# Reordered down-projection units in the dense FFN loop on the tensor engine, and a later split of one early MoE weight unit on the scalar and vector engines

A Trainium2 kernel in raw Bass, reviewed for correctness before it was run.

## The reference

~~~python
import math
import jax, jax.numpy as jnp
from jax import lax
import numpy as np
D_MODEL = 1024
BATCH = 1
SEQ = 256
DEPTH = 2
N_MIXERS = 2
N_GDN_LAYERS = (DEPTH + 1) // 2
N_SB_LAYERS = DEPTH // 2
GDN_HEAD_DIM = 128
GDN_QK_HEADS = D_MODEL // 128
GDN_V_HEADS = 2 * GDN_QK_HEADS
GDN_KEY_DIM = GDN_QK_HEADS * GDN_HEAD_DIM
GDN_VAL_DIM = GDN_V_HEADS * GDN_HEAD_DIM
GDN_CONV_K = 4
GDN_CONV_DIM = 2 * GDN_KEY_DIM + GDN_VAL_DIM
GDN_IN_DIM = GDN_CONV_DIM + GDN_VAL_DIM + 2 * GDN_V_HEADS
GDN_CHUNK = 64
SB_HEAD_DIM = 128
SB_HEADS = D_MODEL // SB_HEAD_DIM
SB_DIM = SB_HEADS * SB_HEAD_DIM
SB_BLOCK = 128
FF_DIM = 7 * D_MODEL // 2
N_EXPERTS = 8
TOP_K = 2
DEEPNORM_ALPHA = (2.0 * DEPTH) ** 0.25
DEEPNORM_BETA = (8.0 * DEPTH) ** -0.25
LN_EPS = 1e-5
RMS_EPS = 1e-6
kernel_name = 'hybrid_gdn_stickbreak_moe_deepnorm'
def layer_norm(x, g, b):
    xf = x.astype(jnp.float32)
    mu = xf.mean(-1, keepdims=True)
    var = jnp.square(xf - mu).mean(-1, keepdims=True)
    y = (xf - mu) * lax.rsqrt(var + LN_EPS) * g.astype(jnp.float32) + b.astype(jnp.float32)
    return y.astype(x.dtype)
def l2norm(x):
    xf = x.astype(jnp.float32)
    return xf * lax.rsqrt(jnp.sum(xf * xf, -1, keepdims=True) + RMS_EPS)
def causal_short_conv(x, w):
    K = w.shape[0]
    S = x.shape[1]
    xp = jnp.pad(x, ((0, 0), (K - 1, 0), (0, 0)))
    y = w[0] * xp[:, 0:S]
    for j in range(1, K):
        y = y + w[j] * xp[:, j:j + S]
    return jax.nn.silu(y)
def chunk_gated_delta_rule(q, k, v, g, beta):
    B, H, S, dk = q.shape
    dv = v.shape[-1]
    C = GDN_CHUNK
    N = S // C
    q = q * (dk ** -0.5)
    qc = q.reshape(B, H, N, C, dk)
    kc = k.reshape(B, H, N, C, dk)
    vc = v.reshape(B, H, N, C, dv)
    bc = beta.reshape(B, H, N, C)
    gcum = jnp.cumsum(g.reshape(B, H, N, C), axis=-1)
    tri = jnp.tril(jnp.ones((C, C), dtype=bool))
    strict = jnp.tril(jnp.ones((C, C), dtype=bool), -1)
    diff = gcum[..., :, None] - gcum[..., None, :]
    decay = jnp.where(tri, jnp.exp(jnp.where(tri, diff, 0.0)), 0.0)
    kb = kc * bc[..., None]
    L = jnp.where(strict, jnp.einsum('bhnid,bhnjd->bhnij', kb, kc) * decay, 0.0)
    eye = jnp.eye(C, dtype=jnp.float32)
    T = lax.linalg.triangular_solve(eye + L, jnp.broadcast_to(eye, L.shape),
                                    left_side=True, lower=True, unit_diagonal=True)
    u = jnp.einsum('bhnij,bhnjd->bhnid', T, vc * bc[..., None])
    w = jnp.einsum('bhnij,bhnjd->bhnid', T, kb * jnp.exp(gcum)[..., None])
    intra = jnp.where(tri, jnp.einsum('bhnid,bhnjd->bhnij', qc, kc) * decay, 0.0)
    def step(state, inp):
        q_i, k_i, u_i, w_i, g_i, a_i = inp
        v_new = u_i - jnp.einsum('bhcd,bhde->bhce', w_i, state)
        o = (jnp.einsum('bhcd,bhde->bhce', q_i * jnp.exp(g_i)[..., None], state)
             + jnp.einsum('bhij,bhje->bhie', a_i, v_new))
        g_last = g_i[..., -1]
        k_dec = k_i * jnp.exp(g_last[..., None] - g_i)[..., None]
        state = state * jnp.exp(g_last)[..., None, None] + jnp.einsum('bhcd,bhce->bhde', k_dec, v_new)
        return state, o
    xs = (qc, kc, u, w, gcum, intra)
    xs = tuple(jnp.moveaxis(a, 2, 0) for a in xs)
    state0 = jnp.zeros((B, H, dk, dv), jnp.float32)
    _, o = lax.scan(step, state0, xs)
    return jnp.moveaxis(o, 0, 2).reshape(B, H, S, dv)
def gated_deltanet(x, w_in, conv_w, a_log, dt_bias, norm_w, w_out):
    B, S, _ = x.shape
    proj = x @ w_in
    o1 = GDN_CONV_DIM
    o2 = o1 + GDN_VAL_DIM
    o3 = o2 + GDN_V_HEADS
    qkv, z, b, a = proj[..., :o1], proj[..., o1:o2], proj[..., o2:o3], proj[..., o3:]
    qkv = causal_short_conv(qkv, conv_w)
    q = qkv[..., :GDN_KEY_DIM].reshape(B, S, GDN_QK_HEADS, GDN_HEAD_DIM)
    k = qkv[..., GDN_KEY_DIM:2 * GDN_KEY_DIM].reshape(B, S, GDN_QK_HEADS, GDN_HEAD_DIM)
    v = qkv[..., 2 * GDN_KEY_DIM:].reshape(B, S, GDN_V_HEADS, GDN_HEAD_DIM).astype(jnp.float32)
    rep = GDN_V_HEADS // GDN_QK_HEADS
    q = jnp.repeat(l2norm(q), rep, axis=2)
    k = jnp.repeat(l2norm(k), rep, axis=2)
    beta = jax.nn.sigmoid(b.astype(jnp.float32))
    g = -jnp.exp(a_log.astype(jnp.float32)) * jax.nn.softplus(a.astype(jnp.float32) + dt_bias.astype(jnp.float32))
    to_bhs = lambda t: jnp.swapaxes(t, 1, 2)
    o = chunk_gated_delta_rule(to_bhs(q), to_bhs(k), to_bhs(v), to_bhs(g), to_bhs(beta))
    o = jnp.swapaxes(o, 1, 2)
    o = o * lax.rsqrt(jnp.mean(o * o, -1, keepdims=True) + RMS_EPS) * norm_w.astype(jnp.float32)
    o = o * jax.nn.silu(z.reshape(B, S, GDN_V_HEADS, GDN_HEAD_DIM).astype(jnp.float32))
    return o.reshape(B, S, GDN_VAL_DIM).astype(x.dtype) @ w_out
def stick_breaking_attention(x, w_in, w_out):
    B, S, _ = x.shape
    proj = x @ w_in
    heads = lambda t: t.reshape(B, S, SB_HEADS, SB_HEAD_DIM).transpose(0, 2, 1, 3)
    q = heads(proj[..., :SB_DIM])
    k = heads(proj[..., SB_DIM:2 * SB_DIM])
    v = heads(proj[..., 2 * SB_DIM:])
    scale = SB_HEAD_DIM ** -0.5
    outs = []
    for i in range(S // SB_BLOCK):
        lo, hi = i * SB_BLOCK, (i + 1) * SB_BLOCK
        z = jnp.einsum('bhtd,bhsd->bhts', q[:, :, lo:hi], k[:, :, :hi]).astype(jnp.float32) * scale
        t_pos = lo + jnp.arange(SB_BLOCK)[:, None]
        s_pos = jnp.arange(hi)[None, :]
        causal = s_pos < t_pos
        log_keep = jnp.where(causal, jax.nn.log_sigmoid(-z), 0.0)
        later = lax.cumsum(log_keep, axis=3, reverse=True) - log_keep
        attn = jnp.where(causal, jnp.exp(jax.nn.log_sigmoid(z) + later), 0.0)
        outs.append(jnp.einsum('bhts,bhsd->bhtd', attn.astype(v.dtype), v[:, :, :hi]))
    o = jnp.concatenate(outs, axis=2)
    return o.transpose(0, 2, 1, 3).reshape(B, S, SB_DIM) @ w_out
def swiglu(x, w_gate, w_up, w_down):
    return (jax.nn.silu(x @ w_gate) * (x @ w_up)) @ w_down
def moe_swiglu(x, router, w_gate, w_up, w_down):
    B, S, D = x.shape
    xt = x.reshape(-1, D)
    logits = (xt @ router).astype(jnp.float32)
    top_val, top_idx = lax.top_k(logits, TOP_K)
    gates = jax.nn.softmax(top_val, axis=-1)
    combine = jnp.sum(jax.nn.one_hot(top_idx, N_EXPERTS, dtype=jnp.float32) * gates[..., None], axis=1)
    combine = combine.astype(x.dtype)
    y = jnp.zeros_like(xt)
    for e in range(N_EXPERTS):
        y = y + combine[:, e:e + 1] * swiglu(xt, w_gate[e], w_up[e], w_down[e])
    return y.reshape(B, S, D)
def setup_inputs(seed: int = 0) -> dict:
    key = jax.random.key(seed)
    ks = jax.random.split(key, 20)
    f32 = jnp.float32
    def nrm(k, shape, scale):
        return jax.random.normal(k, shape, f32) * scale
    x = nrm(ks[0], (BATCH, SEQ, D_MODEL), 1.0)
    gdn_cols = jnp.ones((GDN_IN_DIM,), f32).at[2 * GDN_KEY_DIM:GDN_CONV_DIM].set(DEEPNORM_BETA)
    gdn_w_in = nrm(ks[1], (N_GDN_LAYERS, D_MODEL, GDN_IN_DIM), D_MODEL ** -0.5) * gdn_cols
    gdn_conv_w = nrm(ks[2], (N_GDN_LAYERS, GDN_CONV_K, GDN_CONV_DIM), GDN_CONV_K ** -0.5)
    gdn_a_log = jnp.log(jax.random.uniform(ks[3], (N_GDN_LAYERS, GDN_V_HEADS), f32, 1.0, 16.0))
    dt = jnp.exp(jax.random.uniform(ks[4], (N_GDN_LAYERS, GDN_V_HEADS), f32, math.log(1e-3), math.log(1e-1)))
    gdn_dt_bias = dt + jnp.log(-jnp.expm1(-dt))
    gdn_norm_w = 1.0 + nrm(ks[5], (N_GDN_LAYERS, GDN_HEAD_DIM), 0.02)
    gdn_w_out = nrm(ks[6], (N_GDN_LAYERS, GDN_VAL_DIM, D_MODEL), GDN_VAL_DIM ** -0.5 * DEEPNORM_BETA)
    sb_cols = jnp.ones((3 * SB_DIM,), f32).at[2 * SB_DIM:].set(DEEPNORM_BETA)
    sb_w_in = nrm(ks[7], (N_SB_LAYERS, D_MODEL, 3 * SB_DIM), D_MODEL ** -0.5) * sb_cols
    sb_w_out = nrm(ks[8], (N_SB_LAYERS, SB_DIM, D_MODEL), SB_DIM ** -0.5 * DEEPNORM_BETA)
    ffn_w_gate = nrm(ks[9], (N_GDN_LAYERS, D_MODEL, FF_DIM), D_MODEL ** -0.5)
    ffn_w_up = nrm(ks[10], (N_GDN_LAYERS, D_MODEL, FF_DIM), D_MODEL ** -0.5)
    ffn_w_down = nrm(ks[11], (N_GDN_LAYERS, FF_DIM, D_MODEL), FF_DIM ** -0.5 * DEEPNORM_BETA)
    moe_router = nrm(ks[12], (N_SB_LAYERS, D_MODEL, N_EXPERTS), D_MODEL ** -0.5)
    moe_w_gate = nrm(ks[13], (N_SB_LAYERS, N_EXPERTS, D_MODEL, FF_DIM), D_MODEL ** -0.5)
    moe_w_up = nrm(ks[14], (N_SB_LAYERS, N_EXPERTS, D_MODEL, FF_DIM), D_MODEL ** -0.5)
    moe_w_down = nrm(ks[15], (N_SB_LAYERS, N_EXPERTS, FF_DIM, D_MODEL), FF_DIM ** -0.5 * DEEPNORM_BETA)
    ln_g = 1.0 + nrm(ks[16], (DEPTH, 2, D_MODEL), 0.02)
    ln_b = nrm(ks[17], (DEPTH, 2, D_MODEL), 0.02)
    return {'x': x, 'gdn_w_in': gdn_w_in, 'gdn_conv_w': gdn_conv_w, 'gdn_a_log': gdn_a_log,
            'gdn_dt_bias': gdn_dt_bias, 'gdn_norm_w': gdn_norm_w, 'gdn_w_out': gdn_w_out,
            'sb_w_in': sb_w_in, 'sb_w_out': sb_w_out,
            'ffn_w_gate': ffn_w_gate, 'ffn_w_up': ffn_w_up, 'ffn_w_down': ffn_w_down,
            'moe_router': moe_router, 'moe_w_gate': moe_w_gate, 'moe_w_up': moe_w_up,
            'moe_w_down': moe_w_down, 'ln_g': ln_g, 'ln_b': ln_b}
def reference(x, gdn_w_in, gdn_conv_w, gdn_a_log, gdn_dt_bias, gdn_norm_w, gdn_w_out,
              sb_w_in, sb_w_out, ffn_w_gate, ffn_w_up, ffn_w_down,
              moe_router, moe_w_gate, moe_w_up, moe_w_down, ln_g, ln_b):
    h = x
    for i in range(DEPTH):
        j = i // N_MIXERS
        if i % N_MIXERS == 0:
            mix = gated_deltanet(h, gdn_w_in[j], gdn_conv_w[j], gdn_a_log[j], gdn_dt_bias[j],
                                 gdn_norm_w[j], gdn_w_out[j])
        else:
            mix = stick_breaking_attention(h, sb_w_in[j], sb_w_out[j])
        h = layer_norm(DEEPNORM_ALPHA * h + mix, ln_g[i, 0], ln_b[i, 0])
        if i % 2 == 0:
            ff = swiglu(h, ffn_w_gate[j], ffn_w_up[j], ffn_w_down[j])
        else:
            ff = moe_swiglu(h, moe_router[j], moe_w_gate[j], moe_w_up[j], moe_w_down[j])
        h = layer_norm(DEEPNORM_ALPHA * h + ff, ln_g[i, 1], ln_b[i, 1])
    return h
_drawn_inputs = setup_inputs
def setup_inputs(seed=0):
    import zlib
    import numpy as np
    out = dict(_drawn_inputs(seed))
    spreads = {}
    factors = {'gdn_norm_w': 6.827}
    for name, (base, spread) in spreads.items():
        noise = np.random.default_rng([zlib.crc32(name.encode()), seed]).standard_normal(out[name].shape)
        drawn = base * np.exp(spread * noise) if base else spread * noise
        out[name] = __import__('jax').numpy.asarray(drawn.astype(out[name].dtype))
    for name, factor in factors.items():
        out[name] = (out[name] * factor).astype(out[name].dtype)
    return out
~~~

## The kernel before

This version passed the check below.

Parts that the change does not touch are left out, as marked.

~~~python
from contextlib import ExitStack
import concourse.bass as bass
from concourse import mybir
ALU = mybir.AluOpType
ACT = mybir.ActivationFunctionType
AX_X = mybir.AxisListType.X
F32 = mybir.dt.float32
F32R = mybir.dt.float32r
I32 = mybir.dt.int32
ds = bass.ds
P = 128
SEQ = 256
NT = SEQ // P
D = 1024
KD = D // P
QK = 8
VH = 16
HPG = 4
QPG = HPG // 2
NG = VH // HPG
GROUPS = NG * NT
CONV_DIM = 4096
Z0 = CONV_DIM
BA0 = CONV_DIM + VH * P
FF = 3584
FC = FF // 512
NE = 8
TOPK = 2
SBH = 8
MAX_OVER = 3
ROUNDS = NE + MAX_OVER + 1
ALPHA = 4.0 ** 0.25
LN_EPS = 1e-5
RMS_EPS = 1e-6
SCALE = float(P) ** -0.5
RAW = 6
GRAW = 4
SPLIT = 3
DEEP = 6
CREDIT = 6
UNIT = 2048
A_UNITS = 24
OUT_UNITS = 8
FFN_UNITS = 6 * FC
SBIN_UNITS = 12
SBOUT_UNITS = 4
U_OUT = A_UNITS
U_FFN = U_OUT + OUT_UNITS
U_SBIN = U_FFN + FFN_UNITS
U_SBOUT = U_SBIN + SBIN_UNITS
U_MOE = U_SBOUT + SBOUT_UNITS
CHUNKS = [("k", 0), ("k", 1), ("q", 0), ("z", 0), ("q", 1), ("z", 1), ("v", 0), ("v", 1), ("v", 2), ("v", 3), ("z", 2), ("z", 3)]
CHUNK_COL = {"q": 0, "k": QK * P, "v": 2 * QK * P, "z": Z0}
CHUNK_BANK = [0, 2, 0, 2, 0, 2, 0, 2, 0, 2, 0, 0]
CONVS = [c for c, (kind, _) in enumerate(CHUNKS) if kind != "z"]
ZS = [c for c, (kind, _) in enumerate(CHUNKS) if kind == "z"]
PASSES = [(0, 0), (1, 0), (0, 1), (1, 1)]
SUB = 32
SB_BANK = [0, 4, 2, 6]
MIX_BANK = [4, 5, 2, 3]
SB_CHUNKS = [(2, 0), (0, 0), (1, 0), (0, 1), (1, 1), (2, 1)]
CST_IDENT = 2
CST = 15
SMALL = 16 * 6
# ... lines 65 to 72 left out
def hybrid_trunk(nc, x, gdn_w_in, gdn_conv_w, gdn_a_log, gdn_dt_bias, gdn_norm_w, gdn_w_out,
                 sb_w_in, sb_w_out, ffn_w_gate, ffn_w_up, ffn_w_down,
                 moe_router, moe_w_gate, moe_w_up, moe_w_down, ln_g, ln_b, out):
    with ExitStack() as ctx:
        def sb(name, shape, dt=F32, where=ctx):
            return where.enter_context(nc.sbuf_tensor(name, shape, dt))
        def sem(name):
            return ctx.enter_context(nc.semaphore(name))
# ... lines 81 to 83 left out
        X = sb("X", [P, NT, D])
        cst = sb("cst", [P, 7, P])
        IDENT, LE, GT, LT, NGE, ONES, NONES = (cst[:, i, :] for i in range(7))
# ... lines 87 to 97 left out
        ps = ctx.enter_context(nc.psum_tensor("ps", [P, 8, 512], F32))
# ... lines 99 to 152 left out
        hs0 = sb("hs0", [P, NT, 512], F32, deep_units)
        hTh0 = sb("hTh0", [P, NT, 4, P], F32R, deep_units)
        hTl0 = sb("hTl0", [P, NT, 4, P], F32R, deep_units)
        deep_units.close()
        fs = ExitStack()
# ... lines 158 to 197 left out
        by_slot = nc.dram_tensor("by_slot", (ROUNDS * P, D), F32, kind="Internal").ap()
        meta_by_slot = nc.dram_tensor("meta_by_slot", (ROUNDS * P, 2), F32, kind="Internal").ap()
# ... lines 200 to 241 left out
        y_done, y_last = sem("y_done"), sem("y_last")
        names = ("t", "s", "hh", "h", "hl")
        dense = {n: sem("dense_" + n) for n in names}
        moe = {n: sem("moe_" + n) for n in names}
# ... lines 246 to 467 left out
        def _(act):
# ... lines 469 to 757 left out
            def ffn(base):
# ... lines 759 to 762 left out
                hi(base + 5)
                hidden(dense, 0, hTh0, t)
                with act.Fori(0, FC - 1) as c:
                    for k in range(6):
                        hi(base + 6 + k, c)
                        if k == 2:
                            silu(dense, c + 1, units(base + 5, c), hs0, g)
                    hidden(dense, c + 1, hTh0, t)
                hi(base + 6, FC - 1)
                hi(base + 7, FC - 1)
# ... lines 773 to 791 left out
            def exponential(p):
                act.wait_ge(score_done, p + 1)
                nc.scalar.activation(pair(spl, p), pair_banks(p, 384), ACT.Abs).then_inc(abs_done, 1)
                act.wait_ge(abs_done, p + 1)
                nc.scalar.activation(pair(spl, p), pair(spl, p), ACT.Exp, scale=-1.0).then_inc(decay_done, 1)
            def logarithm(p):
                act.wait_ge(decay_done, p + 1)
                nc.scalar.activation(pair(spl, p), pair(spl, p), ACT.Ln, bias=1.0).then_inc(log_done, 1)
            def weights(p):
                act.wait_ge(capped, p + 1)
                nc.scalar.activation(pair(spl, p), pair(spl, p), ACT.Exp).then_inc(prob_done, 1)
            def mixed_high(p):
                act.wait_ge(mixed, p + 1)
                nc.scalar.activation(aTh[:, 2 * p:2 * p + 2, :].rearrange("p h s -> p (h s)"), ps[:, MIX_BANK[p], :], ACT.Copy)\
                  .then_inc(mixed_hi, 1)
            for j in (2, 3, 4):
                hi(U_SBIN + j)
            values(0)
            for j in (5, 6):
                hi(U_SBIN + j)
            queries(0)
            for j in (7, 8, 9):
                hi(U_SBIN + j)
            exponential(0)
            exponential(1)
            logarithm(0)
            logarithm(1)
            hi(U_SBIN + 10)
            queries(1)
            hi(U_SBIN + 11)
            weights(0)
            weights(1)
            hi(U_SBIN + 12)
            exponential(2)
            exponential(3)
            logarithm(2)
            logarithm(3)
            mixed_high(0)
            mixed_high(1)
            hi(U_SBIN + 13)
            hi(U_SBIN + 14)
            values(1)
            weights(2)
            weights(3)
            hi(U_SBIN + 15)
            mixed_high(2)
            mixed_high(3)
            hi(U_MOE)
            hi(U_MOE + 1)
            layer_norm(2, xTh, (2, 6))
            act.wait_ge(ln_dve[2].sem, ln_dve[2].after("b11"))
            load_ln(3)
            for k in range(2, 6):
                hi(U_MOE + k)
            def expert_rows(r):
                for half in range(2):
                    act.wait_ge(K_pe.sem, K_pe.after(f"x{half}", r))
                    nc.scalar.activation(xeh[:, 4 * half:4 * half + 4, :].rearrange("p k s -> p (k s)"), ps[:, half, :],
                                         ACT.Copy).then_inc(K_act.sem, 1)
            def output_hi(r):
                act.wait_ge(scattered, r + 1)
                act.wait_ge(unit_used, units(U_MOE + 5, FC * r + FC - 1))
                nc.scalar.activation(Yh[:], ps[:, 2:4, :].rearrange("p b n -> p (b n)"), ACT.Copy,
                                     scale=meta[:, ds(r, 1), 0:1].rearrange("p a b -> p (a b)")).then_inc(yh_done, 1)
            def chunk(n, gate, turn, before_silu=None, ahead=False):
                if not ahead:
                    hi(U_MOE + 2, turn)
                    hi(U_MOE + 3, turn)
                if before_silu:
                    before_silu()
                if not ahead:
                    hi(U_MOE + 4, turn)
                silu(moe, n, gate, hs1, slice(0, 1))
                for k in range(6 if ahead else 5, 8):
                    hi(U_MOE + k, turn)
                hidden(moe, n, hTh1, slice(1, 2))
            def round_(r, before_silu=None, ahead=False):
                chunk(FC * r, units(U_MOE + 1, FC * r), FC * r, before_silu, ahead)
                with act.Fori(1, FC) as c:
                    chunk(FC * r + c, units(U_MOE - 1, FC * r + c), FC * r + c)
                expert_rows(r + 1)
            expert_rows(0)
            act.wait_ge(R_dve.sem, R_dve.after("df"))
            nc.scalar.activation(rs["ex"][:], rs["df"][:], ACT.Exp).then_inc(R_act.sem, 1)
            round_(0, ahead=True)
            act.wait_ge(meta_in, 16)
            act.wait_ge(R_dve.sem, R_dve.after("ni"))
            n = act.value_load(idi[0:1, 0:1], min_val=NE, max_val=NE + MAX_OVER)
            with act.Fori(1, n) as r:
                round_(r, lambda: output_hi(r - 1))
            output_hi(n - 1)
            layer_norm(3)
        @block.tensor
        def _(pe):
            pe.sem_inc(unit_used, CREDIT)
            pe.sem_inc(scattered, 1)
            for S in (dense, moe):
                pe.sem_inc(S["t"], 1)
            def split3(o, lh, ll, rh, rl, start, stop):
                nc.tensor.matmul(o, lh, rh, start=start, stop=False, skip_group_check=True)
                nc.tensor.matmul(o, lh, rl, start=False, stop=False, skip_group_check=True)
# ... lines 893 to 946 left out
            def last_pair(j, turn, banks, lhs, stop, turned):
                pe.wait_ge(lo_done, units(j, turn))
                for t, bank in enumerate(banks):
                    for half in range(2):
                        for u in range(2):
# ... lines 952 to 962 left out
                            elif u == 1:
                                last.then_inc(y_done, 1)
            def deep(j, turn, banks, lhs, start, stop, between=None):
                pe.wait_ge(lo_done, units(j, turn))
                for t, bank in enumerate(banks):
# ... lines 968 to 982 left out
            def transpose_normalized(k, banks):
                return lambda t, half: transpose_x(banks[t] + half, t, half, ln_dve[k].sem, ln_dve[k].after(f"b{t}{half}"))
            pe.wait_ge(cst_step, CST_IDENT)
            for t in range(NT):
# ... lines 987 to 1118 left out
            for p in range(2):
                up, down = slice(64 * p, 64 * p + SUB), slice(64 * p + SUB, 64 * p + 64)
                for h in heads:
                    last = nc.tensor.matmul(at(4 + 2 * p, down, h, SUB), tt[up, h, down], t11[up, h, 0:SUB], start=True,
                                            stop=True, skip_group_check=True)
                last.then_inc(x32_done, 1)
            unit(18, (1,))
            pe.wait_ge(unpacked, 2)
            for p in range(2):
                up, down = slice(64 * p, 64 * p + SUB), slice(64 * p + SUB, 64 * p + 64)
                pe.wait_ge(y32_done, 2)
                for h in heads:
                    last = nc.tensor.matmul(at(4 + 2 * p, up, h, SUB), y32[down, h, :], ttc[down, h, :], start=True, stop=True,
                                            skip_group_check=True)
                last.then_inc(u32_done, 1)
            unit(19, (0,))
            pe.wait_ge(t32_done, 2)
            down = slice(SUB, 64)
            for h in heads:
                last = nc.tensor.matmul(at(4, down, h, SUB), ttc[down, h, :], y32[down, h, :], start=True, stop=True,
                                        skip_group_check=True)
            last.then_inc(w_done, 1)
# ... lines 1141 to 1168 left out
            def w0(gr):
                pe.wait_ge(t64_done, 4)
                pe.wait_ge(diag_done, 4)
                pe.wait_ge(vh_done, 2 * gr + 2)
                per_head(4 + gr, lambda h: tt[:, HPG * gr + h, :], lambda h: vh[:, gr, 0, h, :]).then_inc(w0_done, 1)
            def state(gr):
                pe.wait_ge(w0s_done, gr + 1)
                pe.wait_ge(w0k_done, gr + 1)
                per_pair(4 + gr, lambda q: ktok[:, QPG * gr + q, :], ab[:, gr % 2, 1]).then_inc(S_done, 1)
                if gr < 2:
                    pe.wait_ge(vh_done, 2 * NG)
                else:
                    pe.wait_ge(q1_done, gr - 1)
                per_head(2 + gr % 2, lambda h: et[:, HPG * gr + h, :], lambda h: ab[:, gr % 2, 0, h * P:(h + 1) * P])\
                    .then_inc(O0_done, 1)
            def from_state(gr):
                pe.wait_ge(Ss_done, gr + 1)
                per_pair(4 + gr, lambda q: kT[:, 1, QPG * gr + q, :], ab[:, gr % 2, 1]).then_inc(KS_done, 1)
                pe.wait_ge(o0_done, gr + 1)
                per_pair(2 + gr % 2, lambda q: qT[:, 1, QPG * gr + q, :], ab[:, gr % 2, 1]).then_inc(QS_done, 1)
            def w1(gr):
                pe.wait_ge(r_done, gr + 1)
                per_head(4 + gr, lambda h: tt[:, VH + HPG * gr + h, :], lambda h: ab[:, gr % 2, 0, h * P:(h + 1) * P])\
                    .then_inc(w1_done, 1)
            def attend(gr):
                pe.wait_ge(w1s_done, gr + 1)
                per_head(4 + gr, lambda h: et[:, VH + HPG * gr + h, :], lambda h: ab[:, gr % 2, 1, h * P:(h + 1) * P])\
                    .then_inc(AV_done, 1)
            def out_turned(c):
# ... lines 1198 to 1207 left out
            def project_out(u, between=None):
                pe.wait_ge(otl_done, u + 1)
                if u == 0:
                    pe.wait_ge(z_done, 4)
                    pe.wait_ge(o1_done, 2)
                deep(U_OUT + u, 0, (0, 4), lambda t, k: (oTh[:, u % 4, k, t * P:(t + 1) * P], oTl[:, u % 4, k, t * P:(t + 1) * P]),
                     u == 0, False, between)
            w0(0)
            w0(1)
            v_to_tokens(3)
            unit(20, (1,))
            state(0)
            state(1)
            from_state(0)
            from_state(1)
            unit(21, (0,))
            w1(0)
            w1(1)
            w0(2)
            attend(0)
            attend(1)
            w0(3)
            unit(21, (1,))
            state(2)
            state(3)
            from_state(2)
            from_state(3)
            unit(22, (0,))
            w1(2)
            w1(3)
            unit(22, (1,))
            unit(23, (0,))
            out_turned(0)
            out_turned(1)
            unit(23, (1,))
            attend(2)
            attend(3)
            out_turned(2)
            out_turned(3)
            for u in range(OUT_UNITS - 2):
                project_out(u, (lambda: out_turned(7)) if u == 5 else None)
                if 2 <= u <= 4:
                    out_turned(u + 2)
            pe.wait_ge(otl_done, OUT_UNITS)
            last_pair(U_OUT + 6, 0, (0, 4), lambda t, k: (oTh[:, 2 + k // 2, k % 2, t * P:(t + 1) * P],
                                                          oTl[:, 2 + k // 2, k % 2, t * P:(t + 1) * P]),
                      True, transpose_normalized(0, (2, 6)))
            def turned_hidden(S, hs, tiles, banks):
                for t in range(tiles):
                    for m in range(4):
                        last = nc.tensor.transpose(ps[:, banks[t], m * P:(m + 1) * P], hs[:, t, m * P:(m + 1) * P], IDENT)
                last.then_inc(S["t"], 1)
            def ffn(base):
                S, g_banks, u_banks, y_banks = dense, (0, 1), (2, 3), (4, 6)
                def down_units(j, turn, n):
                    pe.wait_ge(S["hl"], n + 1)
                    for half in range(2):
                        deep(j + half, turn, y_banks,
                             lambda t, k: (hTh0[:, t, 2 * half + k, :], hTl0[:, t, 2 * half + k, :]), False, False)
                def chunk(j, turn, n, down):
                    pe.wait_ge(S["s"], n + 1)
                    if down:
                        wide(j, turn, 0, g_banks, xTh, xTl)
                        wide(j + 1, turn, 1, g_banks, xTh, xTl)
                    else:
                        wide_first(j, 1, g_banks, xTh, xTl, transpose_normalized(0, (2, 6)))
                    pe.wait_ge(S["h"], n + 1)
                    pe.wait_ge(S["hl"], n + 1)
                    wide(j + 2, turn, 0, u_banks, xTh, xTl)
                    wide(j + 3, turn, 1, u_banks, xTh, xTl)
                    if down:
                        down_units(j + 4, turn, n)
                    pe.wait_ge(S["h"], n + 2)
                    pe.wait_ge(S["hl"], n + 1)
                    turned_hidden(S, hs0, NT, u_banks)
                chunk(base, 0, 0, False)
                for bank in y_banks:
                    for quarter in range(4):
                        nc.tensor.matmul(ps[:, bank + quarter // 2, quarter % 2 * 256:quarter % 2 * 256 + 256],
                                         zeros[:, 0:P], zeros[:], start=True, stop=True)
                with pe.Fori(0, FC - 1) as c:
                    chunk(base + 4, c, c + 1, True)
                pe.wait_ge(S["hl"], FC + 1)
                last_pair(base + 4, FC - 1, y_banks, lambda t, k: (hTh0[:, t, k, :], hTl0[:, t, k, :]), False,
                          transpose_normalized(1, (0, 2)))
            ffn(U_FFN)
            wide_first(U_SBIN, 2, (4, 5), xTh, xTl, transpose_normalized(1, (0, 2)))
            def scores(p):
                pe.wait_ge(q_copied, p // 2 + 1)
                pe.wait_ge(k_copied, p // 2 + 1)
                if p == 1:
                    pe.wait_ge(v_copied, 1)
                for i in range(2):
                    h, bank = 2 * p + i, SB_BANK[p] + i
                    nc.tensor.matmul(ps[:, bank, 0:SEQ], kTs[:, h, 0:P], qTs[:, h, :], start=True, stop=False,
                                     skip_group_check=True)
                    last = nc.tensor.matmul(ps[:, bank, SEQ:384], kTs[:, h, P:SEQ], qTs[:, h, P:SEQ], start=False, stop=False,
                                            skip_group_check=True)
                last.then_inc(score_done, 1)
            def later_keys(p):
                pe.wait_ge(plus_cut, p + 1)
                for i in range(2):
                    h, bank = 2 * p + i, SB_BANK[p] + i
                    nc.tensor.matmul(ps[:, bank, 0:SEQ], NGE, spl[:, h, 0:2, :], start=False, stop=False, skip_group_check=True)
                    nc.tensor.matmul(ps[:, bank, P:SEQ], NONES, spl[:, h, 2, :], start=False, stop=False, skip_group_check=True)
                    last = nc.tensor.matmul(ps[:, bank, SEQ:384], NGE, spl[:, h, 2, :], start=False, stop=True,
                                            skip_group_check=True)
                last.then_inc(later_done, 1)
            def mix(p):
                pe.wait_ge(prob_cut, p + 1)
                pe.wait_ge(capped, 2 if p < 2 else 3)
                pe.wait_ge(v_copied, p // 2 + 1)
                for i in range(2):
                    h, o = 2 * p + i, i * SEQ
                    nc.tensor.matmul(ps[:, MIX_BANK[p], o:o + SEQ], vs[:, 0, h * P:h * P + P], spl[:, h, 0:2, :], start=i == 0,
                                     stop=False, skip_group_check=True)
                    last = nc.tensor.matmul(ps[:, MIX_BANK[p], o + P:o + SEQ], vs[:, 1, h * P:h * P + P], spl[:, h, 2, :],
                                            start=False, stop=True, skip_group_check=True)
                last.then_inc(mixed, 1)
            def project(u):
                pe.wait_ge(mixed_lo, u + 1)
                if u == 0:
                    pe.wait_ge(v_copied, 2)
                    pe.wait_ge(mixed_lo, 2)
                deep(U_SBOUT + u, 0, (0, 4), lambda t, k: (aTh[:, 2 * u + k, t * P:(t + 1) * P], aTl[:, 2 * u + k, t * P:(t + 1) * P]),
                     u == 0, False)
            def by_channel(j, bank):
# ... lines 1335 to 1362 left out
            turned = transpose_normalized(2, (2, 6))
            last_pair(U_SBOUT + 2, 0, (0, 4), lambda t, k: (aTh[:, 4 + k, t * P:(t + 1) * P], aTl[:, 4 + k, t * P:(t + 1) * P]),
                      True, turned)
            def logits(t, half):
# ... lines 1367 to 1391 left out
            def clear(banks):
                for bank in banks:
                    nc.tensor.matmul(ps[:, bank, 0:2], zeros[:, 0:P], zeros[:, 0:2], start=True, stop=True)
            def expert_rows(r, half):
                for k in range(4):
                    c = (4 * half + k) * P
# ... lines 1398 to 1406 left out
            def scatter(r, final=False):
# ... lines 1408 to 1419 left out
                last.then_inc(scattered, 1)
            def down_units(j, turn, n):
                pe.wait_ge(moe["hl"], n + 2)
                for half in range(2):
                    deep(j + half, turn, (2,),
                         lambda t, k: (hTh1[:, t, 2 * half + k, :], hTl1[:, t, 2 * half + k, :]), False, False)
            def round_(r, before_turn):
                pe.wait_ge(K_act.sem, K_act.after("h1", r))
# ... lines 1428 to 1437 left out
                with pe.Fori(0, FC - 1) as c:
                    n = n0 + c
                    pe.wait_ge(moe["s"], n + 2)
                    for half in range(2):
                        wide(U_MOE + 4 + half, n, half, (0,), xeh, xel)
                    pe.wait_ge(moe["hl"], n + 2)
                    for half in range(2):
                        wide(U_MOE + 6 + half, n, half, (1,), xeh, xel)
                    down_units(U_MOE + 8, n, n)
                    pe.wait_ge(moe["h"], n + 3)
                    turned_hidden(moe, hs1, 1, (1,))
                pe.wait_ge(rows_sem, 16 * (r + 1))
                pe.wait_ge(moe["s"], n0 + FC + 1)
                expert_rows(r + 1, 0)
                pe.wait_ge(moe["hl"], n0 + FC + 1)
                expert_rows(r + 1, 1)
                down_units(U_MOE + 4, n0 + FC - 1, n0 + FC - 1)
            clear(range(4, 8))
            pe.wait_ge(R_dve.sem, R_dve.after("pick1"))
            for half in range(2):
                first_rows(half)
            round_(0, lambda: pe.wait_ge(R_dve.sem, R_dve.after("st")))
            pe.wait_ge(R_dve.sem, R_dve.after("ni"))
            n = pe.value_load(idi[0:1, 0:1], min_val=NE, max_val=NE + MAX_OVER)
            with pe.Fori(1, n) as r:
                round_(r, lambda: scatter(r - 1))
            scatter(n - 1, True)
        @block.vector
        def _(dve):
            V = nc.vector
            dve.sem_inc(lo_done, CREDIT)
            for S in (dense, moe):
                dve.sem_inc(S["h"], 1)
                dve.sem_inc(S["hl"], 1)
            def lo(j, turn=0):
                dve.wait_ge(hi_done, j + 6 * turn + 1)
# ... lines 1474 to 1480 left out
            def layer_norm(k, y_banks, y_unit, th=None, tl=None, banks=None):
                L, A = ln_dve[k], ln_act[k]
                def columns(h):
                    return slice(512 * h, 512 * h + 512)
                def residual(t, h):
# ... lines 1486 to 1494 left out
                    V.scalar_tensor_tensor(out=X[:, t, columns(h)], in0=X[:, t, columns(h)], scalar=ALPHA,
                                           in1=ps[:, y_banks[t] + h, :], op0=ALU.mult, op1=ALU.add).then_inc(L.sem, 1)
                def statistics(t, h):
                    dve.wait_ge(L.sem, L.after(f"r{t}{h}"))
# ... lines 1499 to 1788 left out
            def hidden_lo(S, n, hTh, hTl, banks):
                dve.wait_ge(S["hh"], n + 2)
                V.tensor_tensor(hTl[:].rearrange("p t m d -> p t (m d)"), ps[:, banks, :],
                                hTh[:].rearrange("p t m d -> p t (m d)").bitcast(F32), ALU.subtract).then_inc(S["hl"], 1)
            def ffn(base):
                u = slice(2, 4)
# ... lines 1795 to 1798 left out
                lo(base + 5)
                hidden_lo(dense, 0, hTh0, hTl0, u)
                with dve.Fori(0, FC - 1) as c:
                    for k in range(6):
                        lo(base + 6 + k, c)
                        if k == 3:
                            hidden(dense, c + 1, units(base + 7, c), hs0, u)
                    hidden_lo(dense, c + 1, hTh0, hTl0, u)
                lo(base + 6, FC - 1)
                lo(base + 7, FC - 1)
# ... lines 1809 to 1819 left out
            def pair(p):
                return spl[:, 2 * p:2 * p + 2].rearrange("p h b s -> p h (b s)")
            def softplus(p):
                dve.wait_ge(log_done, p + 1)
                V.scalar_tensor_tensor(out=pair(p), in0=pair_banks(p), scalar=0.0, in1=pair(p), op0=ALU.max, op1=ALU.add)\
                 .then_inc(plus_done, 1)
                dve.wait_ge(plus_done, p + 1)
                V.tensor_tensor(diagonal(p), diagonal(p), for_diag, ALU.mult).then_inc(plus_cut, 1)
            def exponent(p):
                dve.wait_ge(later_done, p + 1)
                V.tensor_scalar(pair(p), pair_banks(p), 0.0, None, ALU.min).then_inc(capped, 1)
            def weights(p):
                dve.wait_ge(prob_done, p + 1)
                V.tensor_tensor(diagonal(p), diagonal(p), for_diag, ALU.mult).then_inc(prob_cut, 1)
            def mixed_low(p):
                dve.wait_ge(mixed_hi, p + 1)
                V.tensor_tensor(aTl[:, 2 * p:2 * p + 2, :].rearrange("p h s -> p (h s)"), ps[:, MIX_BANK[p], :],
                                aTh[:, 2 * p:2 * p + 2, :].rearrange("p h s -> p (h s)").bitcast(F32), ALU.subtract)\
                 .then_inc(mixed_lo, 1)
            for j in (2, 3, 4, 5, 6, 7):
                lo(U_SBIN + j)
            keys(0)
            lo(U_SBIN + 8)
            lo(U_SBIN + 9)
            softplus(0)
            softplus(1)
            lo(U_SBIN + 10)
            lo(U_SBIN + 11)
            exponent(0)
            exponent(1)
            weights(0)
            weights(1)
            keys(1)
            lo(U_SBIN + 12)
            mixed_low(0)
            mixed_low(1)
            softplus(2)
            softplus(3)
            lo(U_SBIN + 13)
            lo(U_SBIN + 14)
            exponent(2)
            exponent(3)
            weights(2)
            weights(3)
            lo(U_SBIN + 15)
            mixed_low(2)
            mixed_low(3)
            lo(U_MOE)
            lo(U_MOE + 1)
            layer_norm(2, (0, 4), U_SBOUT + SBOUT_UNITS - 1, xTh, xTl, (2, 6))
            def expert_rows(r):
                for half in range(2):
                    dve.wait_ge(K_act.sem, K_act.after(f"h{half}", r))
                    v = slice(4 * half, 4 * half + 4)
                    V.tensor_tensor(xel[:, v, :].rearrange("p k s -> p (k s)"), ps[:, half, :],
                                    xeh[:, v, :].rearrange("p k s -> p (k s)").bitcast(F32), ALU.subtract)\
                     .then_inc(K_dve.sem, 1)
            def step(name, ins):
                ins.then_inc(R_dve.sem, 1)
                dve.wait_ge(R_dve.sem, R_dve.after(name))
            def experts(v):
                return v.broadcast_to([P, NT, NE])
            first = iota[:, 0:NE]
            step("z", V.memset(ids[:], 0.0))
            step("bf", V.tensor_tensor(before[:], first.unsqueeze(1).broadcast_to([P, NE, NE]),
                                       first.unsqueeze(2).broadcast_to([P, NE, NE]), ALU.is_lt))
            step("ba", V.tensor_scalar(base[:], first, -float(P), float(P * (NE - 1)), ALU.mult, ALU.add))
            dve.wait_ge(R_pe.sem, R_pe.after("lgT"))
            step("lgT", V.tensor_copy(lgT, ps[0:NE, 0, 0:SEQ]))
            idx = iota[:, 0:NE].unsqueeze(1).broadcast_to([P, NT, NE])
            dve.wait_ge(R_pe.sem, R_pe.after("lg"))
            step("lg", V.tensor_copy(rt["lg"][:].rearrange("p t e -> p (t e)"), ps[:, 1, 0:NT * NE]))
            for k, (lg, m, eq, ca, i_, rest) in enumerate((("lg", "m1", "eq1", "ca", "i1", "l2"),
                                                           ("l2", "m2", "eq2", "c2", "i2", None))):
                step(m, V.tensor_reduce(rs[m][:], rt[lg][:], AX_X, ALU.max))
                step(eq, V.tensor_tensor(rt[eq][:], rt[lg][:], experts(rs[m][:]), ALU.is_ge))
                step(ca, V.scalar_tensor_tensor(out=rt[ca][:], in0=rt[eq][:], scalar=-99.0, in1=idx, op0=ALU.mult,
                                                op1=ALU.add))
                step(i_, V.tensor_reduce(rs[i_][:], rt[ca][:], AX_X, ALU.min))
                step(f"oh{k + 1}", V.tensor_tensor(oh[:, k], rt[ca][:], experts(rs[i_][:]), ALU.is_equal))
                if rest:
                    step(rest, V.scalar_tensor_tensor(out=rt[rest][:], in0=oh[:, k], scalar=-3.0e38, in1=rt[lg][:],
                                                      op0=ALU.mult, op1=ALU.add))
            step("mask", V.tensor_tensor(rt["mask"][:], oh[:, 0], oh[:, 1], ALU.add))
            def each(v):
                return v.unsqueeze(1).broadcast_to([P, NT, NE])
            rank = ps[:, 2, 0:NT * NE].rearrange("p (t e) -> p t e", e=NE)
            step("far", V.tensor_scalar(far[:], rt["mask"][:, :, 0], -4.0 * SEQ, 4.0 * SEQ, ALU.mult, ALU.add))
            dve.wait_ge(R_pe.sem, R_pe.after("rk"))
            step("at0", V.tensor_tensor(at0[:], far[:], rank[:, :, 0], ALU.add))
            for t in range(NT):
                step(f"pick{t}", V.tensor_scalar(pick[:, t, :], iota[:], at0[:, t:t + 1], None, ALU.is_equal))
            step("df", V.tensor_tensor(rs["df"][:], rs["m2"][:], rs["m1"][:], ALU.subtract))
            lo(U_MOE + 2)
            expert_rows(0)
            lo(U_MOE + 3)
            lo(U_MOE + 4)
            dve.wait_ge(R_pe.sem, R_pe.after("tot"))
            step("ov", V.tensor_scalar(ov[:], ps[:, 3, 0:NE], float(P), None, ALU.is_gt))
            step("ovb", V.tensor_tensor(ovb[:], before[:], ov[:].unsqueeze(1).broadcast_to([P, NE, NE]), ALU.mult))
            step("ovp", V.tensor_reduce(ovp[:], ovb[:], AX_X, ALU.add))
            step("oa", V.scalar_tensor_tensor(out=over_at[:], in0=ovp[:], scalar=float(P), in1=base[:], op0=ALU.mult,
                                              op1=ALU.add))
            step("pa", V.scalar_tensor_tensor(out=rt["past"][:], in0=rank, scalar=float(P), in1=each(over_at[:]),
                                              op0=ALU.is_ge, op1=ALU.mult))
            step("st", V.scalar_tensor_tensor(out=rt["slot"][:], in0=idx, scalar=float(P), in1=rank, op0=ALU.mult,
                                              op1=ALU.add))
            step("ss", V.tensor_tensor(rt["slot"][:], rt["slot"][:], rt["past"][:], ALU.add))
            step("os", V.tensor_tensor(ohs[:], oh[:], rt["slot"][:].unsqueeze(1).broadcast_to([P, TOPK, NT, NE]), ALU.mult))
            step("sl", V.tensor_reduce(slots[:], ohs[:], AX_X, ALU.add))
            step("si", V.tensor_copy(sloti[:], slots[:].rearrange("p k t -> p (k t)")))
            def gates():
                for k in range(TOPK):
                    step(f"td{k}", V.tensor_copy(metas[:, k, :, 1], tokid[:]))
                dve.wait_ge(R_act.sem, R_act.after("ex"))
                step("sm", V.tensor_scalar(rs["sm"][:], rs["ex"][:], 1.0, None, ALU.add))
                step("p1", V.reciprocal(metas[:, 0, :, 0:1], rs["sm"][:]))
                step("p2", V.tensor_tensor(metas[:, 1, :, 0:1], rs["ex"][:], metas[:, 0, :, 0:1], ALU.mult))
                def by_extra(v):
                    return v.unsqueeze(1).broadcast_to([P, MAX_OVER, NE])
                step("in", V.tensor_tensor(ind[:], by_extra(ovp[:]), iota[:, 0:MAX_OVER].unsqueeze(2)
                                           .broadcast_to([P, MAX_OVER, NE]), ALU.is_equal))
                step("im", V.tensor_tensor(ind[:], ind[:], by_extra(ov[:]), ALU.mult))
                step("pi", V.tensor_tensor(ind[:], ind[:], by_extra(first), ALU.mult))
                step("ii", V.tensor_reduce(ids[:, 1:1 + MAX_OVER], ind[:], AX_X, ALU.add))
                step("no", V.tensor_reduce(ids[:, 0:1], ov[:], AX_X, ALU.add))
                step("nc", V.tensor_scalar(ids[:, 0:1], ids[:, 0:1], float(NE), None, ALU.add))
                step("ni", V.tensor_copy(idi[:], ids[:]))
            def output_lo(r):
                dve.wait_ge(scattered, r + 1)
                V.tensor_scalar(back[:], tokens[:], meta[:, ds(r, 1), 1:2].rearrange("p a b -> p (a b)"), None,
                                ALU.is_equal).then_inc(back_done, 1)
                dve.wait_ge(yh_done, r + 1)
                V.scalar_tensor_tensor(out=Yl[:], in0=ps[:, 2:4, :].rearrange("p b n -> p (b n)"),
                                       scalar=meta[:, ds(r, 1), 0:1].rearrange("p a b -> p (a b)"), in1=Yh[:].bitcast(F32),
                                       op0=ALU.mult, op1=ALU.subtract).then_inc(yl_done, 1)
            def chunk(n, up, turn, before_hidden=None, ahead=False):
                if not ahead:
                    lo(U_MOE + 2, turn)
                    lo(U_MOE + 3, turn)
                if before_hidden:
                    before_hidden()
                if not ahead:
# ... lines 1963 to 1968 left out
            def round_(r, before_hidden=None, ahead=False):
# ... lines 1970 to 1972 left out
                with dve.Fori(1, FC) as c:
                    chunk(FC * r + c, units(U_MOE + 1, FC * r + c), FC * r + c)
                expert_rows(r + 1)
            lo(U_MOE + 5)
            round_(0, gates, ahead=True)
# ... lines 1978 to 1980 left out
            with dve.Fori(1, n) as r:
                round_(r, lambda: output_lo(r - 1))
            output_lo(n - 1)
            layer_norm(3, (4, 6), None)
_INS = ["x", "gdn_w_in", "gdn_conv_w", "gdn_a_log", "gdn_dt_bias", "gdn_norm_w", "gdn_w_out", "sb_w_in", "sb_w_out",
        "ffn_w_gate", "ffn_w_up", "ffn_w_down", "moe_router", "moe_w_gate", "moe_w_up", "moe_w_down", "ln_g", "ln_b"]
def kernel(**inputs):
# ... lines 1988 to 1992 left out
    for name in _INS:
        a = np.ascontiguousarray(inputs[name])
        arrays[f"in_{name}"] = a
        args.append(nc.dram_tensor(f"in_{name}", a.shape, mybir.dt.from_np(a.dtype), kind="ExternalInput").ap())
    args.append(nc.dram_tensor("out_0", (1, SEQ, D), F32, kind="ExternalOutput").ap())
# ... lines 1998 to 2001 left out
~~~

## The change

In the dense FFN, the two down-projection units of the previous chunk are placed on either side of the transpose of the new hidden chunk. The tensor engine then has matmuls to run while the scalar and vector engines split the transposed hidden tile. Around the third layer norm, the high and low split of weight unit `U_MOE + 1` moves behind the norm. The first gathered expert rows are also split one unit earlier in the vector queue, which shortens the path into the MoE.

~~~diff
--- before.py
+++ after.py
@@ -836,13 +836,12 @@
             hi(U_SBIN + 15)
             mixed_high(2)
             mixed_high(3)
             hi(U_MOE)
-            hi(U_MOE + 1)
             layer_norm(2, xTh, (2, 6))
             act.wait_ge(ln_dve[2].sem, ln_dve[2].after("b11"))
             load_ln(3)
-            for k in range(2, 6):
+            for k in range(1, 6):
                 hi(U_MOE + k)
             def expert_rows(r):
                 for half in range(2):
                     act.wait_ge(K_pe.sem, K_pe.after(f"x{half}", r))
@@ -1258,13 +1257,10 @@
                         last = nc.tensor.transpose(ps[:, banks[t], m * P:(m + 1) * P], hs[:, t, m * P:(m + 1) * P], IDENT)
                 last.then_inc(S["t"], 1)
             def ffn(base):
                 S, g_banks, u_banks, y_banks = dense, (0, 1), (2, 3), (4, 6)
-                def down_units(j, turn, n):
-                    pe.wait_ge(S["hl"], n + 1)
-                    for half in range(2):
-                        deep(j + half, turn, y_banks,
-                             lambda t, k: (hTh0[:, t, 2 * half + k, :], hTl0[:, t, 2 * half + k, :]), False, False)
+                def down_unit(j, turn, half):
+                    deep(j + half, turn, y_banks, lambda t, k: (hTh0[:, t, 2 * half + k, :], hTl0[:, t, 2 * half + k, :]), False, False)
                 def chunk(j, turn, n, down):
                     pe.wait_ge(S["s"], n + 1)
                     if down:
                         wide(j, turn, 0, g_banks, xTh, xTl)
@@ -1275,12 +1271,14 @@
                     pe.wait_ge(S["hl"], n + 1)
                     wide(j + 2, turn, 0, u_banks, xTh, xTl)
                     wide(j + 3, turn, 1, u_banks, xTh, xTl)
                     if down:
-                        down_units(j + 4, turn, n)
+                        down_unit(j + 4, turn, 0)
                     pe.wait_ge(S["h"], n + 2)
                     pe.wait_ge(S["hl"], n + 1)
                     turned_hidden(S, hs0, NT, u_banks)
+                    if down:
+                        down_unit(j + 4, turn, 1)
                 chunk(base, 0, 0, False)
                 for bank in y_banks:
                     for quarter in range(4):
                         nc.tensor.matmul(ps[:, bank + quarter // 2, quarter % 2 * 256:quarter % 2 * 256 + 256],
@@ -1864,9 +1862,8 @@
             lo(U_SBIN + 15)
             mixed_low(2)
             mixed_low(3)
             lo(U_MOE)
-            lo(U_MOE + 1)
             layer_norm(2, (0, 4), U_SBOUT + SBOUT_UNITS - 1, xTh, xTl, (2, 6))
             def expert_rows(r):
                 for half in range(2):
                     dve.wait_ge(K_act.sem, K_act.after(f"h{half}", r))
@@ -1909,10 +1906,11 @@
             step("at0", V.tensor_tensor(at0[:], far[:], rank[:, :, 0], ALU.add))
             for t in range(NT):
                 step(f"pick{t}", V.tensor_scalar(pick[:, t, :], iota[:], at0[:, t:t + 1], None, ALU.is_equal))
             step("df", V.tensor_tensor(rs["df"][:], rs["m2"][:], rs["m1"][:], ALU.subtract))
+            lo(U_MOE + 1)
+            expert_rows(0)
             lo(U_MOE + 2)
-            expert_rows(0)
             lo(U_MOE + 3)
             lo(U_MOE + 4)
             dve.wait_ge(R_pe.sem, R_pe.after("tot"))
             step("ov", V.tensor_scalar(ov[:], ps[:, 3, 0:NE], float(P), None, ALU.is_gt))
~~~

## The check

The check is the build for the chip, then a run in the instruction-level simulator with its race detector on. The run must end, and the outputs must be finite and agree with the reference within bounds. The ways it can end:

A. it passes
B. a data race: two accesses to the same memory (SBUF, PSUM or DRAM) that nothing orders, a PSUM bank conflict among them
C. a semaphore race: a wait that different increments can meet, or an increment or clear that is not ordered with a wait and can change what the wait sees
D. deadlock or hang: instructions wait on each other for ever, whether the build finds the cycle, the simulator stops, or the run times out
E. NaN or inf turns up in an output or on the way
F. wrong values: finite, but they differ from the reference by more than the check allows
G. a read of memory that was never written or still holds another tile's data, or an access out of bounds
H. the build refuses the kernel: no space, an operand or instruction that the hardware rules do not allow, or a check of the builder such as low-precision accumulation
I. the chip stops the program with an error

## The review, before the run

**FFN operands `hTh0` / `hTl0` (highest risk).** Both are single tiles, `[P, NT, 4, P]`. ACT writes `hTh0` in `hidden(dense, c + 1, hTh0, t)`. DVE writes `hTl0` in `hidden_lo`, whose only visible wait is `dve.wait_ge(S["hh"], n + 2)`. PE reads both in the down units.

In the old order both down units of chunk c were issued before `turned_hidden`. The increment `last.then_inc(S["t"], 1)` therefore also showed that every read of the old hidden chunk had finished. That was the write-after-read guard.

Trip c = 0 of the new loop (n = 1, base = U_FFN = 32) on PE:
- Gate units 36 and 37, then `hl` >= 2, then up units 38 and 39.
- `down_unit(j + 4, turn, 0)` uses unit 40 and reads m = 0, 1 of chunk 0.
- Wait `h` >= 3, then `turned_hidden`, which raises `t` from 2 to 3.
- `down_unit(j + 4, turn, 1)` uses unit 41 and reads `hTh0[:, t, 2 + k, :]` and `hTl0[:, t, 2 + k, :]`, still chunk 0.

`t` = 3 is what releases ACT's `hidden(dense, 1, ...)`. That body is left out, but its arguments are only the semaphore set, n, the tile and the banks. It carries no unit gate such as `silu` gets from `units(base + 5, c)`. It overwrites all four m blocks with chunk 1, and `hidden_lo` then overwrites `hTl0`.

Can another wait order these writes after unit 41? Before `hidden`, ACT runs `hi(base + 6 + k, c)` up to unit 43. With three split slots, `hi(43)` needs unit 40 used; with six it needs unit 37. Neither covers unit 41.

The DVE side gives no cover either. `lo(base + 9)` (unit 41) precedes DVE's `hidden`, so it orders unit 41's weights before the transpose, not its matmuls. `hidden_lo` is only behind `hh`. The next-trip `hl` wait on PE protects reads of the new chunk, not the old ones.

So ACT's write of `hTh0` and DVE's write of `hTl0` are unordered with unit 41's matmuls, on each of the FC - 1 = 6 trips. Unit 41 covers two token tiles, two column halves and two k blocks in split products, so the window is wide. If the writes land early, m = 2, 3 of the wrong chunk are multiplied by this chunk's down weights.

**Removed `hl` wait.** `down_units` waited `hl` >= n + 1. `chunk` already waits for that value before the up units, so this is safe.

**PSUM.** The transposes write banks 2 and 3, and the down units accumulate in banks 4 to 7. No new bank overlap appears. `deep` keeps start = False on cleared banks.

**Unit counts.** PE still consumes 40 then 41, so `unit_used` rises in order. `h` needs `lo(41)`, which needs `hi(41)`, and neither waits for unit 41 to be used. No cycle.

**Loop tail.** `last_pair(base + 4, FC - 1, ...)` follows `hl` >= FC + 1 and has no new transposed hidden behind it. Safe.

**MoE move.**
- `hi(U_MOE + 1)` still precedes `hi(U_MOE + 2)` on ACT, and `lo` stays in index order on DVE, so `hi_done` and `lo_done` keep their meaning.
- Layer norm 2 needs only the SBOUT units, and `lo(U_MOE)` follows `hi(U_MOE)`.
- DVE now reaches `expert_rows(0)` after `lo(U_MOE + 1)`. ACT reaches its `expert_rows(0)` after `hi(U_MOE + 5)`.
- With six raw slots, unit `U_MOE + 5` needs only `lo(U_MOE - 1)`, already issued. The routing steps before `df` do not need MoE weights. No deadlock.

**Shapes, dtypes, numerics.** Operand slices and split products are unchanged. No new uninitialised read.

**Least trusted place:** `down_unit(j + 4, turn, 1)` after `turned_hidden`. Wrong values could follow, but the race detector should report the unordered access first.

A 5%, B 87%, C 1%, D 2%, E 0%, F 4%, G 1%, H 0%, I 0%.

Forecast: B

## The result

The version failed with a data race.

~~~text
RaceCondition: Single-core race (core 0)
WRITE(hTh0) without proper synchronization with prior op READ(hTh0) which is PE instruction #1909, but this WRITE is only synchronized with PE instructions through #1901.
Prior Instruction I-3967 :  PE Matmult out=[dt.float32@ps_set+2560:[[4096, 128], [1, 512]]] in=[dt.float32r@w_lo_set+512:[[6144, 128], [1, 512]], dt.float32r@hTh0_set+256:[[1024, 128], [1, 128]]] start_tensor_calc=False stop_tensor_calc=False tile_size=(128, 128) tile_position=(0, 0) 
Current Instruction I-1424 : ACT Activation wait:S[dense_t]>=R[Activation_tmp_1421] out=[dt.float32r@hTh0_set:[[1024, 128], [1, 1024]]] in=[dt.float32@ps_set+1024:[[4096, 128], [1, 1024]], 0, 1, 0] func=ActivationFunctionType.Copy  update:S[dense_hh]++1
~~~

## The repair

A later version passed the same check. Against the failing version:

~~~diff
--- before.py
+++ after.py
@@ -1252,38 +1252,39 @@
                                                           oTl[:, 2 + k // 2, k % 2, t * P:(t + 1) * P]),
                       True, transpose_normalized(0, (2, 6)))
             def turned_hidden(S, hs, tiles, banks):
                 for t in range(tiles):
                     for m in range(4):
                         last = nc.tensor.transpose(ps[:, banks[t], m * P:(m + 1) * P], hs[:, t, m * P:(m + 1) * P], IDENT)
                 last.then_inc(S["t"], 1)
             def ffn(base):
                 S, g_banks, u_banks, y_banks = dense, (0, 1), (2, 3), (4, 6)
-                def down_unit(j, turn, half):
-                    deep(j + half, turn, y_banks, lambda t, k: (hTh0[:, t, 2 * half + k, :], hTl0[:, t, 2 * half + k, :]), False, False)
+                def down_units(j, turn, n):
+                    pe.wait_ge(S["hl"], n + 1)
+                    for half in range(2):
+                        deep(j + half, turn, y_banks,
+                             lambda t, k: (hTh0[:, t, 2 * half + k, :], hTl0[:, t, 2 * half + k, :]), False, False)
                 def chunk(j, turn, n, down):
                     pe.wait_ge(S["s"], n + 1)
                     if down:
                         wide(j, turn, 0, g_banks, xTh, xTl)
                         wide(j + 1, turn, 1, g_banks, xTh, xTl)
                     else:
                         wide_first(j, 1, g_banks, xTh, xTl, transpose_normalized(0, (2, 6)))
                     pe.wait_ge(S["h"], n + 1)
                     pe.wait_ge(S["hl"], n + 1)
                     wide(j + 2, turn, 0, u_banks, xTh, xTl)
                     wide(j + 3, turn, 1, u_banks, xTh, xTl)
                     if down:
-                        down_unit(j + 4, turn, 0)
+                        down_units(j + 4, turn, n)
                     pe.wait_ge(S["h"], n + 2)
                     pe.wait_ge(S["hl"], n + 1)
                     turned_hidden(S, hs0, NT, u_banks)
-                    if down:
-                        down_unit(j + 4, turn, 1)
                 chunk(base, 0, 0, False)
                 for bank in y_banks:
                     for quarter in range(4):
                         nc.tensor.matmul(ps[:, bank + quarter // 2, quarter % 2 * 256:quarter % 2 * 256 + 256],
                                          zeros[:, 0:P], zeros[:], start=True, stop=True)
                 with pe.Fori(0, FC - 1) as c:
                     chunk(base + 4, c, c + 1, True)
                 pe.wait_ge(S["hl"], FC + 1)
                 last_pair(base + 4, FC - 1, y_banks, lambda t, k: (hTh0[:, t, k, :], hTl0[:, t, k, :]), False,
~~~

## Which parts matter

Each of these was run through the same check:

- only the part of the repair at lines 1279 to 1280 (from `if down:`) of the failing version: deadlocked ("DeadlockException: Deadlock detected! / simulate(): machine quiescent with 6 timeline(s) still parked — deadlock: /   core 0 I-1424: parked on SemWait { wait: SyncWait { sync_type: semaphore, id: 209, ant_name: Some("dense_t"), wait_mode: sem_ge_reg, wait_value: None, wait_reg: Some("Activation_tmp_1421") }, receive_overhead_ns: 8 }")

## Why

**The fault.** In the dense FFN loop the change put the second down unit behind the transposes:

`turned_hidden(S, hs0, NT, u_banks)`
`if down:`
`down_unit(j + 4, turn, 1)`

`turned_hidden` ends with `last.then_inc(S["t"], 1)`. ACT's `hidden(dense, c + 1, hTh0, t)` waits for that count and then writes the whole of `hTh0`, which has only one copy. Before the change both down units of the previous chunk stood ahead of the transposes. The count on `dense_t` therefore meant two things: the new chunk lies in PSUM, and PE has finished reading the old one. After the change it means only the first.

**The message.**
- The write is `ACT Activation wait:S[dense_t]>=R[Activation_tmp_1421]`. It copies from `ps_set+1024` (banks 2 and 3) and writes 1024 elements per partition at `hTh0_set`. `NT * 4 * P` = 1024, so it covers the full tile.
- The read is at `hTh0_set+256`. 256 = 2 · 128, so it is t = 0, m = 2. In the loop `2 * half + k` = 2 needs half = 1, which is the moved unit.
- Its output `ps_set+2560` is 5 · 512, bank 5: the second column half of y bank 4.
- The write is synchronized through PE #1901 and the read is #1909, eight later. Suppose #1901 is the last transpose and `deep` runs t, column half, k and then the three products of `split3`. Then #1902 to #1907 are bank 4, #1908 is the first product in bank 5 and #1909 is its second, `lh, rl`. That agrees with `w_lo_set` in the message. The body of `deep` is left out, so this order is inferred.

The message does not say which trip it saw. The code has the same order on each of the `FC - 1` trips. `hTl0` should have the same hole, because the visible wait of `hidden_lo` is on `hh`, which this ACT write raises. The tool names only `hTh0`.

**The repair.** The restored `down_units(j + 4, turn, n)` issues both halves before `turned_hidden`, and the trailing call is deleted. Every read of the old chunk then precedes the transposes in PE's order, so `dense_t` again covers them. This is a cure, not a silenced check: the write now waits on a count raised behind all the reads.

**Which lines count.** The deletion of the trailing `if down:` and its call was run alone and deadlocked. That version leaves out one unit on every loop trip instead of moving it.
- In ACT's trip, `hidden` comes after the `hi` calls and `silu`, and it waits for `dense_t`.
- In the PE loop, the raise of `dense_t` in `turned_hidden` comes after the waits for `h` and `hl`.
- The report shows ACT parked on `dense_t`, and PE never made the raise. What stopped PE is not printed. The likely reason is that waits elsewhere still count on the missing unit in `unit_used`.

So the deletion and the earlier placement are needed together. The `pe.wait_ge(S["hl"], n + 1)` inside `down_units` repeats a wait already made in `chunk` before the up units. Placing `down_unit(j + 4, turn, 1)` directly after `down_unit(j + 4, turn, 0)` should do without it (not run). The rename back to `down_units` is only form.

The moves around `U_MOE + 1` have nothing to do with the race. The repair leaves them in place and that version passes.

**Not settled.** No run shows whether the values came out wrong, or which timelines were parked besides ACT in the deadlock of the part.

## On a chip

It could well do harm: the engines run independently and are ordered only by semaphores (the Trainium skill, "Trainium Architecture — The Big Picture"), so ACT may overwrite m = 2 and 3 while PE still has products of the second down unit to run. The down weights would then multiply the next chunk's hidden values, which are finite but wrong, and nothing in the printed code would report it. This rests on that page and the code; no chip run is shown.

## The review in hindsight

The review forecast B and named the cause. The deciding step was to ask what the count on `dense_t` used to promise: "In the old order … also showed that every read of the old hidden chunk had finished." It then wrote out one trip with unit numbers and found `t` raised while unit 41 still had to read chunk 0.

It also looked for any other wait that might cover unit 41: the `hi` calls with three or six slots, `lo(base + 9)`, and the next trip's `hl`. It showed that none does. The body of ACT's `hidden` was left out, and the review inferred its gate from the arguments. The tool's `wait:S[dense_t]` agrees with that.

It called the removed `hl` wait and the `U_MOE + 1` moves safe. The passing version keeps the moves, which supports the second. The first was not tested alone. No real flaw in the reasoning shows.

## What to carry to other kernels

When work is moved past a semaphore increment, list everything that increment used to prove, including that earlier reads of a single-copy buffer were over. A "data ready" count often serves as the "buffer free" count as well, and a read moved behind it loses that guard. When taking such a move back, put the work in its old place rather than only deleting it: deleting the late unit alone deadlocked here.
